# Transformer layers with attention, gated recurrence and streamed split-weight feed-forward networks

A Trainium2 kernel in raw Bass, and a series of changes to it. Each change is traced through the code, then its result is given.

Weights stream through a ring of three `raw` slots. SP loads a unit, ACT copies it into `w_hi`, DVE subtracts to form `w_lo`, and PE multiplies with three partial products in `three`. The semaphores `w_landed`, `w_hi_ready`, `w_lo_ready` and `w_released` count units across all eleven phases, 209 in all. Each `Ffn` makes 11 steps, most of them inside `Fori` loops, and hands `ffn_act`, `ffn_gu`, `gu_hi` and `gu_lo` between ACT, DVE and PE by further counts. `Recurrence` builds its masked score matrix `hg_st` level by level: ACT makes `hg_e`, DVE makes `hg_kh` and `hg_qh`, PE multiplies them into PSUM, and DVE copies the result under a mask, ordered by `e_ready`, `kq_ready`, `mm_done` and `read_done`.

## The inputs

The reference program's inputs, by name, type and shape:

~~~text
x: float32 [1, 256, 1024]
ffn1_norm: float32 [2, 1024]
ffn1_w_gate: float32 [2, 1024, 2816]
ffn1_w_up: float32 [2, 1024, 2816]
ffn1_w_down: float32 [2, 2816, 1024]
mix_norm: float32 [2, 1024]
ffn2_norm: float32 [2, 1024]
ffn2_w_gate: float32 [2, 1024, 2816]
ffn2_w_up: float32 [2, 1024, 2816]
ffn2_w_down: float32 [2, 2816, 1024]
even_w_in: float32 [1, 1024, 1536]
a_q_norm: float32 [1, 64]
a_k_norm: float32 [1, 64]
b_sink: float32 [1, 8]
even_w_out: float32 [1, 1024, 1024]
odd_w_qkv: float32 [1, 1024, 3072]
c_rel_bias: float32 [1, 16, 15, 31]
odd_w_out: float32 [1, 1024, 1024]
final_norm: float32 [1024]
ln_emb_g_2: float32 [1024]
ln_emb_b_2: float32 [1024]
w_in_2: float32 [1, 1024, 3592]
fox_f_bias_2: float32 [1, 8]
fox_norm_g_2: float32 [1, 512]
hgrn_lower_bounds_2: float32 [1, 512]
hgrn_norm_g_2: float32 [1, 512]
w_o_2: float32 [1, 1024, 1024]
ln_mix_g_2: float32 [1, 1024]
ln_mix_b_2: float32 [1, 1024]
w_up_2: float32 [1, 1024, 5632]
conv_w_2: float32 [1, 3, 5632]
conv_b_2: float32 [1, 5632]
w_down_2: float32 [1, 2816, 1024]
ln_ffn_g_2: float32 [1, 1024]
ln_ffn_b_2: float32 [1, 1024]
~~~

## The kernel

This version passes the check below. Parts that the changes do not touch are left out, as marked.

~~~python
from contextlib import ExitStack
import numpy as np
import concourse.bass as bass
from concourse import mybir
F32 = mybir.dt.float32
F32R = mybir.dt.float32r
I32 = mybir.dt.int32
U32 = mybir.dt.uint32
ACT = mybir.ActivationFunctionType
ALU = mybir.AluOpType
AX_X = mybir.AxisListType.X
P = 128
S = 256
TB = S // P
DM = 1024
KC = DM // P
FF = 2816
UNIT = 2048
RING = 3
LOOKAHEAD = 2
FF_STEPS = FF // 256
EPS_RMS = 1e-6
EPS_LN = 1e-5
ALPHA = 2.0 ** 0.25
NEG = -1e30
HD = 64
SCALE = HD ** -0.5
GRID_W = 64
NA_KW = 16
REL_W = 2 * NA_KW - 1
REL_H = 15
LEVELS = (32, 16, 8, 4, 2, 1)
RSQRT_MAGIC = 1597463007.0
C_IDENT = 0
C_ROPE = C_IDENT + P
C_WIN = C_ROPE + 4 * TB * HD
C_NB = C_WIN + TB * S
C_CAUSAL = C_NB + S
C_LEVEL = C_CAUSAL + TB * S
C_ZERO = C_LEVEL + 64 * len(LEVELS)
C_SEL = C_ZERO + 64
C_N = C_SEL + 8 * P
def constant_table():
# ... lines 44 to 64 left out
    c = np.arange(P)[:, None] % GRID_W
    first = np.clip(c - NA_KW // 2, 0, GRID_W - NA_KW)
    kc = key % GRID_W
    kc = GRID_W - 1 - kc
    t[:, C_NB:C_NB + S] = np.where((kc >= first) & (kc < first + NA_KW), 0, 8 * NEG)
    s = np.arange(P)[:, None]
    for n, m in enumerate(LEVELS):
# ... lines 72 to 74 left out
    for h in range(8):
        t[h, C_SEL + h * P:C_SEL + (h + 1) * P] = 1
    return t
def build(nc, io, out):
    ctx = ExitStack()
    with ctx:
        def sb(name, shape, dt=F32):
            return ctx.enter_context(nc.sbuf_tensor(name, shape, dt))
        def sem(name):
            return ctx.enter_context(nc.semaphore(name))
        raw = [sb(f"raw{n}", [P, UNIT]) for n in range(RING)]
        w_hi = [sb(f"w_hi{n}", [P, UNIT], F32R) for n in range(RING)]
        w_lo = [sb(f"w_lo{n}", [P, UNIT], F32R) for n in range(RING)]
        X = sb("x_tok", [P, TB, DM])
        XN = sb("xn_tok", [P, TB, DM])
        T = sb("t_feat", [P, KC, S])
        h_hi = sb("h_hi", [P, KC, S], F32R)
        h_lo = sb("h_lo", [P, KC, S], F32R)
        gu_hi = sb("gu_hi", [P, 2, S], F32R)
        gu_lo = sb("gu_lo", [P, 2, S], F32R)
        consts = sb("consts", [P, C_SEL])
        rowvec = sb("rowvec", [P, 2, DM])
        QKT = sb("qk_feat", [P, 16, S])
        V = sb("v_tok", [P, TB, DM])
        s_sb = sb("s_sb", [P, 2, 512])
        p_sb = sb("p_sb", [P, 2, 512])
        pt_sb = sb("pt_sb", [P, 2, 2, S])
        arena = sb("arena", [P, 8192])
        cols = sb("cols", [P, 56])
        convc = sb("convc", [P, 4, 44])
        ss = sb("ss", [P, 24])
        nt = sb("nt", [P, 4, 24])
        mx = sb("mx", [P, 16, 2])
        negm = sb("negm", [P, 16, 2])
        rsum = sb("rsum", [P, 16, 2])
        rinv = sb("rinv", [P, 16, 2])
        esink = sb("esink", [P, 8, 2])
        sink = sb("sink", [P, 8])
        fbias = sb("fbias", [8, 1])
        bn = sb("bn", [P, TB, 2, 6])
        mv = sb("mv", [P, TB, 2])
        cq = sb("cq", [P, TB, 8])
        PS = ctx.enter_context(nc.psum_tensor("ps", [P, 8, 512], F32))
        ident = consts[:, C_IDENT:C_IDENT + P]
# ... lines 119 to 128 left out
        PJ = arena[:, 0:3072].rearrange("p (t n) -> p t n", t=TB)
        R = arena[:, 3072:5632].rearrange("p (t n) -> p t n", t=TB)
# ... lines 131 to 141 left out
        hg_qh = arena[:, 2048:3072].rearrange("p (h t) -> p h t", h=4)
        hg_st = arena[:, 3072:4096].rearrange("p (b t) -> p b t", b=8)
        hg_s2 = T[:, 0:2, :].rearrange("p a b -> p (a b)").rearrange("p (h t) -> p h t", h=4)
        hg_q = QKT[:, 8:12, :]
        hg_f = QKT[:, 12:16, :]
        wf = s_sb[:, 0, 0:64].rearrange("p (k n) -> p k n", k=KC)
        sel = V[0:8, 0, :].rearrange("p (h q) -> p h q", h=8)
        f_z = p_sb[0:8, 0, 0:256]
        f_a = p_sb[0:8, 0, 256:512]
        f_m = p_sb[0:8, 1, 0:256]
        f_c = p_sb[0:8, 1, 256:512]
        w_landed = [sem(f"w_landed{n}") for n in range(RING)]
        w_hi_ready = sem("w_hi_ready")
        w_lo_ready = sem("w_lo_ready")
        w_released = sem("w_released")
        FFN_UNITS = 3 * FF_STEPS
        sizes = [("ffn1_0", FFN_UNITS), ("even_in", 6), ("even_out", 4), ("ffn2_0", FFN_UNITS),
                 ("ffn1_1", FFN_UNITS), ("odd_in", 12), ("odd_out", 4), ("ffn2_1", FFN_UNITS),
                 ("rec_in", 14), ("rec_out", 4), ("conv_ffn", FFN_UNITS)]
        first_unit, total = {}, 0
        for name, n in sizes:
            first_unit[name] = total
            total += n
        TOTAL_UNITS = total
        def split_hi(act, n, i=0):
            if isinstance(i, int) and n + 3 * i >= TOTAL_UNITS:
                return
            slot = n % RING
            act.wait_ge(w_landed[slot], 16 * i + 16 * (n // RING + 1))
            if n >= RING:
                act.wait_ge(w_released, 3 * i + (n - RING + 1))
            act.activation(w_hi[slot][:, :], raw[slot][:, :], ACT.Copy).then_inc(w_hi_ready, 1)
        def split_lo(dve, n, i=0):
            if isinstance(i, int) and n + 3 * i >= TOTAL_UNITS:
                return
            slot = n % RING
            dve.wait_ge(w_hi_ready, 3 * i + (n + 1))
            dve.tensor_tensor(w_lo[slot][:, :], raw[slot][:, :], w_hi[slot][:, :].bitcast(F32),
                              ALU.subtract).then_inc(w_lo_ready, 1)
        def load_unit(sp, n, src, view, i=0):
            slot = n % RING
            if n >= RING or not isinstance(i, int):
                sp.wait_ge(w_lo_ready, 3 * i + (n - RING + 1))
            sp.dma_start(view(raw[slot]), src).then_inc(w_landed[slot], 16)
        def feat_view(w):
            return w[:, :].rearrange("p (k n) -> p k n", k=KC)
        def tok_view(w):
            return w[:, :].rearrange("p (k n) -> p k n", k=4)
        def down_view(w):
            return w[:, :].rearrange("p (k n) -> p k n", k=2)
        def feat_src(w, col):
            return w[:, bass.ds(col, 256)].rearrange("(k p) n -> p k n", p=P)
        def tok_src(w, half, col):
            return w[half * 512:(half + 1) * 512, col:col + 512].rearrange("(k p) n -> p k n", p=P)
        def down_src(w, row):
            return w[bass.ds(row, 256), :].rearrange("(k p) n -> p k n", p=P)
        def three(mm, o, ahi, alo, bhi, blo, first, last):
            mm(o, ahi, bhi, start=first, stop=False)
            mm(o, alo, bhi, start=False, stop=False)
            return mm(o, ahi, blo, start=False, stop=last)
        def feat_unit(pe, n, bank, i=0):
            slot = n % RING
            pe.wait_ge(w_lo_ready, 3 * i + (n + 1))
            for t in range(2):
                for k in range(KC):
                    a, b = feat_view(w_hi[slot]), feat_view(w_lo[slot])
                    last = three(pe.matmul, PS[:, bank, t * S:(t + 1) * S],
                                 a[:, k, t * P:(t + 1) * P], b[:, k, t * P:(t + 1) * P],
                                 h_hi[:, k, :], h_lo[:, k, :], k == 0, k == KC - 1)
            last.then_inc(w_released, 1)
        def tok_unit(pe, n, half, banks):
            slot = n % RING
            pe.wait_ge(w_lo_ready, n + 1)
            a, b = tok_view(w_hi[slot]), tok_view(w_lo[slot])
            for tb in range(TB):
                for k in range(4):
# ... lines 218 to 221 left out
            last.then_inc(w_released, 1)
        def down_unit(pe, n, first, last_unit, i=0):
            slot = n % RING
            pe.wait_ge(w_lo_ready, 3 * i + (n + 1))
            a, b = down_view(w_hi[slot]), down_view(w_lo[slot])
            for k in range(2):
                for tb in range(TB):
                    for half in range(2):
                        last = three(pe.matmul, PS[:, 4 + 2 * tb + half, :],
                                     gu_hi[:, k, tb * P:(tb + 1) * P], gu_lo[:, k, tb * P:(tb + 1) * P],
                                     a[:, k, half * 512:(half + 1) * 512], b[:, k, half * 512:(half + 1) * 512],
                                     first and k == 0, last_unit and k == 1)
            return last.then_inc(w_released, 1)
        def chain(name):
# ... lines 236 to 240 left out
            return link
        dlink = chain("dve_step")
        alink = chain("act_step")
        plink = chain("pool_step")
        def rsqrt(dve, x, n):
# ... lines 246 to 261 left out
            def __init__(self, at, gain=None, src=None):
                self.at, self.gain, self.rms = at, gain, src is None
                self.src = XN if src is None else src
# ... lines 265 to 285 left out
            def act(self, act):
                if self.rms:
                    act.wait_ge(self.x_ready, self.at + 1)
                    act.activation(XN[:, 0, :], X[:, 0, :], ACT.Square, scale=1.0 / 32.0,
                                   accum_out=ss[:, 0:1]).then_inc(self.square, 1)
                for j in range(4):
                    if j % 2:
                        self.stage(act, j, self.t_act)
                        act.wait_ge(self.t_act, self.at * 2 + j // 2 + 1)
                    else:
                        act.wait_ge(self.t_dve, self.at * 2 + j // 2 + 1)
                    act.activation(h_hi[:, 2 * j:2 * j + 2, :], T[:, 2 * j:2 * j + 2, :], ACT.Copy).then_inc(self.hi, 1)
# ... lines 298 to 314 left out
        class Ffn:
            act_done = sem("ffn_act_done")
            gu_done = sem("ffn_gu_done")
            guhi_done = sem("ffn_guhi_done")
            gulo_done = sem("ffn_gulo_done")
            def __init__(self, at, name, wg, wu, wd, norm, after, conv=False):
                self.u0, self.b = first_unit[name], at * FF_STEPS
                self.wg, self.wu, self.wd, self.norm, self.after, self.conv = wg, wu, wd, norm, after, conv
                if conv:
                    self.tap2 = sem(name + "_tap2")
                    self.tap1 = sem(name + "_tap1")
                    self.a_conv = sem(name + "_a_conv")
                    self.u_conv = sem(name + "_u_conv")
            def sp(self, sp):
                u = self.u0
                load_unit(sp, u, feat_src(self.wg, 0), feat_view)
                load_unit(sp, u + 1, feat_src(self.wu, 0), feat_view)
                with sp.Fori(0, FF_STEPS - 1) as i:
                    load_unit(sp, u + 2, feat_src(self.wg, i * 256 + 256), feat_view, i)
                    load_unit(sp, u + 3, feat_src(self.wu, i * 256 + 256), feat_view, i)
                    load_unit(sp, u + 4, down_src(self.wd, i * 256), down_view, i)
                load_unit(sp, u + 3 * FF_STEPS - 1, down_src(self.wd, FF - 256), down_view)
            def pe(self, pe):
                u = self.u0
# ... lines 339 to 342 left out
                self.up(pe, u + 3, 1, 0, 1)
                pe.wait_ge(self.gulo_done, self.b + 1)
                down_unit(pe, u + 4, True, False)
                with pe.Fori(0, FF_STEPS - 2) as i:
                    self.up(pe, u + 5, 0, i, i + 2)
                    self.up(pe, u + 6, 1, i, i + 2)
                    pe.wait_ge(self.gulo_done, i + (self.b + 2))
                    down_unit(pe, u + 7, False, False, i)
                pe.wait_ge(self.gulo_done, self.b + FF_STEPS)
                down_unit(pe, u + 3 * FF_STEPS - 1, False, True)
            def up(self, pe, n, which, i, free):
                if free is not None:
                    if self.conv:
                        pe.wait_ge(self.a_conv if which == 0 else self.u_conv, free)
                    else:
                        pe.wait_ge(self.act_done if which == 0 else self.gu_done, free + self.b)
                feat_unit(pe, n, which, i)
            def conv_tap2(self, act, which, i, at):
# ... lines 361 to 367 left out
            def conv_taps(self, dve, which, i):
                dve.wait_ge(self.tap2, 2 * i + (which + 1))
                dst = ffn_act if which == 0 else ffn_up
                for t in range(2):
                    tile = i * 2 + (22 * which + t)
                    y = dst[:, t * S + 1:(t + 1) * S]
                    m = dve.scalar_tensor_tensor(y, PS[:, which, t * S:(t + 1) * S - 1],
                                                 convc[:, 1, bass.ds(tile, 1)], y, ALU.mult, ALU.add)
                m.then_inc(self.tap1, 1)
                dve.wait_ge(self.tap1, 2 * i + (which + 1))
                for t in range(2):
                    tile = i * 2 + (22 * which + t)
                    y = dst[:, t * S + 2:(t + 1) * S]
                    m = dve.scalar_tensor_tensor(y, PS[:, which, t * S:(t + 1) * S - 2],
                                                 convc[:, 0, bass.ds(tile, 1)], y, ALU.mult, ALU.add)
                m.then_inc(self.a_conv if which == 0 else self.u_conv, 1)
            def act_step(self, act, i, first):
                u, r = self.u0, (0 if first else i - 1)
                if first:
                    at_g, at_u = 0, 0
                    split_hi(act, u + 2)
                else:
                    at_g = 3 * r + 2
                    at_u = 3 * r + 2
                    split_hi(act, u + 4, i=r)
                if self.conv:
                    self.conv_tap2(act, 0, i, at_g)
                split_hi(act, u + 3 if first else u + 5, i=r)
                if self.conv:
                    self.conv_tap2(act, 1, i, at_u)
                    act.wait_ge(self.a_conv, i + 1)
                    act.activation(ffn_act, ffn_act, ACT.Gelu).then_inc(self.act_done, 1)
                else:
                    act.wait_ge(w_released, u + 1 + at_g)
                    act.activation(ffn_act, PS[:, 0, :], ACT.Silu).then_inc(self.act_done, 1)
                if not first:
                    split_hi(act, u + 6, i=r)
                act.wait_ge(self.gu_done, i + (self.b + 1))
                if not first:
                    act.wait_ge(w_released, u + 3 * r + 5)
                act.activation(gu_hi[:, :, :], ffn_gu.rearrange("p (t s) -> p t s", t=2), ACT.Copy)\
                   .then_inc(self.guhi_done, 1)
            def act(self, act):
                self.act_step(act, 0, True)
                self.act_step(act, 1, False)
                end = FF_STEPS - 2 if self.conv else FF_STEPS - 1
                with act.Fori(1, end) as i:
                    self.act_step(act, i + 1, False)
                if self.conv:
                    self.act_step(act, FF_STEPS - 1, False)
                split_hi(act, self.u0 + 3 * FF_STEPS + 1)
            def dve_step(self, dve, i, first):
                u, r = self.u0, (0 if first else i - 1)
                split_lo(dve, u + 2 if first else u + 4, i=r)
                if self.conv:
                    self.conv_taps(dve, 0, i)
                split_lo(dve, u + 3 if first else u + 5, i=r)
                if self.conv:
                    self.conv_taps(dve, 1, i)
                    dve.wait_ge(self.u_conv, i + 1)
                    dve.wait_ge(self.act_done, i + (self.b + 1))
                    if not first:
                        dve.wait_ge(self.gulo_done, i + self.b)
                    dve.tensor_tensor(ffn_gu, ffn_act, ffn_up, ALU.mult).then_inc(self.gu_done, 1)
                else:
                    dve.wait_ge(w_released, u + 2 if first else u + 3 * r + 4)
                    dve.wait_ge(self.act_done, i + (self.b + 1))
                    if not first:
                        dve.wait_ge(self.gulo_done, i + self.b)
                    dve.tensor_tensor(ffn_gu, PS[:, 1, :], ffn_act, ALU.mult).then_inc(self.gu_done, 1)
                if not first:
                    split_lo(dve, u + 6, i=r)
                dve.wait_ge(self.guhi_done, i + (self.b + 1))
                dve.tensor_tensor(gu_lo[:, :, :], ffn_gu.rearrange("p (t s) -> p t s", t=2),
                                  gu_hi[:, :, :].bitcast(F32), ALU.subtract).then_inc(self.gulo_done, 1)
            def dve(self, dve):
                self.dve_step(dve, 0, True)
                end = FF_STEPS - 2 if self.conv else FF_STEPS - 1
                with dve.Fori(0, end) as i:
                    self.dve_step(dve, i + 1, False)
                if self.conv:
                    self.dve_step(dve, FF_STEPS - 1, False)
                split_lo(dve, self.u0 + 3 * FF_STEPS + 1)
                dve.wait_ge(w_released, self.u0 + 3 * FF_STEPS)
                for tb in range(TB):
                    for half in range(2):
                        x = X[:, tb, half * 512:(half + 1) * 512]
                        y = PS[:, 4 + 2 * tb + half, :]
                        if self.conv:
                            m = dve.scalar_tensor_tensor(x, x, ALPHA, y, ALU.mult, ALU.add)
                        else:
                            m = dve.scalar_tensor_tensor(x, y, 0.5, x, ALU.mult, ALU.add)
                m.then_inc(self.after, 1)
        class OutProj:
            def __init__(self, name, w, ready, after, alpha=None):
                self.u0, self.w, self.ready, self.after, self.alpha = first_unit[name], w, ready, after, alpha
            def sp(self, sp):
                for c in range(2):
                    for half in range(2):
                        load_unit(sp, self.u0 + 2 * c + half, tok_src(self.w, half, c * 512), tok_view)
            def pe(self, pe):
                self.ready(pe)
                for c in range(2):
                    for half in range(2):
                        tok_unit(pe, self.u0 + 2 * c + half, half, (2 * c, 2 * c + 1))
            def act(self, act):
                for j in range(4):
                    split_hi(act, self.u0 + j + LOOKAHEAD)
            def dve(self, dve):
                for c in range(2):
                    for half in range(2):
                        split_lo(dve, self.u0 + 2 * c + half + LOOKAHEAD)
                    dve.wait_ge(w_released, self.u0 + 2 * c + 2)
                    for tb in range(TB):
                        x = X[:, tb, c * 512:(c + 1) * 512]
                        y = PS[:, 2 * c + tb, :]
                        if self.alpha is None:
                            m = dve.tensor_tensor(x, y, x, ALU.add)
                        else:
                            m = dve.scalar_tensor_tensor(x, x, self.alpha, y, ALU.mult, ALU.add)
                m.then_inc(self.after, 1)
        class Attention:
            def __init__(self, name, heads, q, k, v, bias, sink_of=None, token_out=False, rows_reversed=False):
                self.n, self.q, self.k, self.v, self.bias = heads, q, k, v, bias
                self.sink_of, self.token_out, self.rows_reversed = sink_of, token_out, rows_reversed
                self.scores = sem(name + "_scores")
                self.max_ready = sem(name + "_max")
                self.exp_done = sem(name + "_exp")
                self.p_ready = sem(name + "_p")
                self.turned = sem(name + "_turned")
                self.pt_ready = sem(name + "_pt")
                self.out_ready = sem(name + "_out")
                self.hi = sem(name + "_hi")
                self.lo = sem(name + "_lo")
                self.start = sem(name + "_start")
# ... lines 503 to 541 left out
            def dve_max(self, dve, g):
# ... lines 543 to 556 left out
                dlink(dve, m)
                if self.sink_of is not None and self.sink_of(g) is not None:
                    s = self.sink_of(g)
                    dve.tensor_scalar(negm[:, g, :], mx[:, g, :], s, -1.0, ALU.max, ALU.mult).then_inc(self.max_ready, 1)
# ... lines 561 to 592 left out
            def act(self, act):
                for s in range(self.n + 3):
                    if s < self.n:
                        self.act_exp(act, s)
                    if 1 <= s <= self.n:
                        self.act_turned(act, s - 1)
                    if not self.token_out and s >= 3 and s % 2 == 0:
                        pair = (s - 4) // 2
                        act.wait_ge(self.out_ready, 2 * pair + 2)
                        act.activation(h_hi[:, pair, :], PS[:, 4 + pair % 2, 0:S], ACT.Copy).then_inc(self.hi, 1)
            def dve(self, dve):
                for s in range(self.n + 3):
                    if s < self.n:
                        self.dve_max(dve, s)
                    if 1 <= s <= self.n:
                        self.dve_scale(dve, s - 1)
                    if not self.token_out and s >= 3 and s % 2 == 0:
                        pair = (s - 4) // 2
                        dve.wait_ge(self.hi, pair + 1)
                        dve.tensor_tensor(h_lo[:, pair, :], PS[:, 4 + pair % 2, 0:S], h_hi[:, pair, :].bitcast(F32),
                                          ALU.subtract).then_inc(self.lo, 1)
            def ready(self, pe):
                pe.wait_ge(self.lo, self.n // 2)
        class EvenIn:
            def __init__(self, norm, att):
                self.u0, self.norm, self.att = first_unit["even_in"], norm, att
                self.pj_act = sem("even_pj_act")
                self.pj_dve = sem("even_pj_dve")
                self.rope = [sem("even_rope_a"), sem("even_rope_b")]
                self.turned = sem("even_turned")
                self.const = sem("even_const")
# ... lines 624 to 652 left out
            def act(self, act):
                for c in range(3):
                    for half in range(2):
                        split_hi(act, self.u0 + 2 * c + half + LOOKAHEAD)
                    act.wait_ge(w_released, self.u0 + 2 * c + 2)
                    act.activation(PJ[:, 0, c * 512:(c + 1) * 512], PS[:, 2 * (c % 2), :], ACT.Copy)\
                       .then_inc(self.pj_act, 1)
                for n in (0, 2, 3, 5):
                    dst, src = self.evac(act, n)
                    m = act.activation(dst, src, ACT.Copy)
                m.then_inc(self.att.start, 1)
            def rotate(self, eng, link, br, tb):
                x0 = 768 * br
# ... lines 666 to 686 left out
            def dve(self, dve):
# ... lines 688 to 710 left out
                for n in (1, 4):
                    dst, src = self.evac(dve, n)
                    m = dve.tensor_copy(dst, src)
                m.then_inc(self.att.start, 1)
            def pool(self, pool):
                pool.wait_ge(self.pj_act, 3)
# ... lines 717 to 719 left out
        class OddIn:
            def __init__(self, norm, att):
                self.u0, self.norm, self.att = first_unit["odd_in"], norm, att
                self.act_out = sem("odd_act_out")
                self.dve_out = sem("odd_dve_out")
# ... lines 725 to 739 left out
            def take(self, eng, mine, split, copy, out):
                for j in range(8):
                    split(eng, self.u0 + j + LOOKAHEAD)
                    if j % 2 == mine:
                        eng.wait_ge(w_released, self.u0 + j + 1)
                        m = copy(QKT[:, 2 * j:2 * j + 2, :], PS[:, j % 4, :].rearrange("p (a s) -> p a s", a=2))
                        m.then_inc(out, 1)
                for c in range(2):
                    for half in range(2):
                        split(eng, self.u0 + 8 + 2 * c + half + LOOKAHEAD)
                    eng.wait_ge(w_released, self.u0 + 8 + 2 * c + 2)
                    m = copy(V[:, mine, c * 512:(c + 1) * 512], PS[:, 4 + 2 * c + mine, :])
                m.then_inc(self.att.start, 1)
            def act(self, act):
                self.take(act, 0, split_hi, lambda o, i: act.activation(o, i, ACT.Copy), self.act_out)
            def dve(self, dve):
                self.take(dve, 1, split_lo, lambda o, i: dve.tensor_copy(o, i), self.dve_out)
# ... lines 757 to 775 left out
        QA, KA, VA, FA = 0, 512, 1024, 1536
        QR, FR, IR, GR = 1544, 2056, 2568, 3080
        class RecIn:
            PLAN = [("f", QA, 0), ("f", KA, 4), ("t", VA, 0), ("f", QR, 8), ("t", GR, 1), ("f", FR, 12), ("t", IR, 2)]
            def __init__(self, norm, att):
                self.u0, self.norm, self.att = first_unit["rec_in"], norm, att
                self.wf_in = sem("rec_wf_in")
                self.f_done = sem("rec_f_done")
                self.f_chain = sem("rec_f_chain")
                self.c_ready = sem("rec_c_ready")
                self.c_turned = sem("rec_c_turned")
                self.cq_ready = sem("rec_cq_ready")
                self.c_wide = sem("rec_c_wide")
                self.bias_done = sem("rec_bias_done")
                self.sel_free = sem("rec_sel_free")
                self.act_out = sem("rec_act_out")
                self.dve_out = sem("rec_dve_out")
# ... lines 793 to 803 left out
            def pe(self, pe):
# ... lines 805 to 810 left out
                for group, (kind, _, _) in enumerate(self.PLAN):
# ... lines 812 to 827 left out
                    if group == 1:
                        for pair in range(4):
# ... lines 830 to 832 left out
                            for a in range(2):
                                m = pe.matmul(PS[:, bank, a * S:(a + 1) * S], sel[:, 2 * pair + a, :], f_m,
                                              start=True, stop=True)
                            m.then_inc(self.c_wide, 1)
            def take(self, eng, mine, split, copy, out, extra):
                n = self.u0
                for group, (kind, _, dst) in enumerate(self.PLAN):
                    b = self.banks(group)[mine]
                    for j in range(2):
                        split(eng, n + LOOKAHEAD)
                        n += 1
                        if kind == "f" and j == mine:
                            eng.wait_ge(w_released, n)
                            copy(QKT[:, dst + 2 * j:dst + 2 * j + 2, :],
                                 PS[:, b, :].rearrange("p (a s) -> p a s", a=2), group).then_inc(out, 1)
                    if kind == "t":
                        eng.wait_ge(w_released, n)
                        if dst == 0:
                            eng.wait_ge(self.c_wide, 4)
                        o = (V[:, mine, 0:512], hg_gate[:, mine, :], V[:, mine, 512:1024])[dst]
                        copy(o, PS[:, b, :], group).then_inc(out, 1)
                    extra(group)
            def act(self, act):
                act.wait_ge(self.f_done, 1)
                alink(act, act.activation(f_z, PS[0:8, 6, 0:S], ACT.Identity, bias=fbias[:, 0:1]))
                alink(act, act.activation(f_a, f_z, ACT.Abs))
                alink(act, act.activation(f_a, f_a, ACT.Exp, scale=-1.0))
                act.activation(f_a, f_a, ACT.Ln, bias=1.0).then_inc(self.f_chain, 1)
                def extra(group):
                    if group == 6:
                        act.wait_ge(self.dve_out, 6)
                        act.wait_ge(self.act_out, 6)
                        alink(act, act.activation(hg_d[:, :, :], hg_f, ACT.Abs))
                        alink(act, act.activation(hg_d[:, :, :], hg_d[:, :, :], ACT.Exp, scale=-1.0))
                        act.activation(hg_d[:, :, :], hg_d[:, :, :], ACT.Ln, bias=1.0).then_inc(self.att.start, 1)
                def copy(o, i, group):
                    return act.activation(o, i, ACT.Copy)
                self.take(act, 0, split_hi, copy, self.act_out, extra)
            def dve(self, dve):
                dve.wait_ge(self.f_chain, 1)
                dlink(dve, dve.tensor_scalar(f_m, f_z, 0.0, None, ALU.min))
                dlink(dve, dve.tensor_tensor(f_m, f_m, f_a, ALU.subtract))
                for c in range(4):
                    dlink(dve, dve.tensor_tensor_scan(f_c[:, c * 64:(c + 1) * 64], f_m[:, c * 64:(c + 1) * 64],
                                                      zeros[0:8, :], 0.0 if c == 0 else f_c[:, c * 64 - 1:c * 64],
                                                      ALU.add, ALU.add))
                dlink(dve, dve.tensor_scalar(f_m, f_c, -8.0, None, ALU.mult))
                dve.tensor_scalar(f_c, f_c, 8.0, None, ALU.mult).then_inc(self.c_ready, 1)
                def extra(group):
                    if group == 0:
                        dve.wait_ge(self.c_turned, 1)
                        dlink(dve, dve.tensor_copy(cq[:, :, :], PS[:, 6, 0:16].rearrange("p (t h) -> p t h", t=TB)))
                    if group == 1:
                        for pair in range(4):
                            dve.wait_ge(self.c_wide, pair + 1)
                            for a in range(2):
                                h = 2 * pair + a
                                for tb in range(TB):
                                    m = dve.scalar_tensor_tensor(
                                        fox_bias[:, h, tb, :], PS[:, 4 + pair % 2, a * S:(a + 1) * S],
                                        cq[:, tb, h:h + 1], causal_mask[:, tb, :], ALU.add, ALU.add)
                            m.then_inc(self.bias_done, 1)
                def copy(o, i, group):
                    return dve.tensor_copy(o, i)
                self.take(dve, 1, split_lo, copy, self.dve_out, extra)
                dve.wait_ge(self.bias_done, 4)
                dve.tensor_copy(cq[:, :, :], cq[:, :, :]).then_inc(self.att.start, 1)
        class Recurrence:
            def __init__(self, att):
                self.att = att
                self.k_arg = sem("hg_k_arg")
                self.k_ready = sem("hg_k_ready")
                self.b_ready = sem("hg_b_ready")
                self.d_ready = sem("hg_d_ready")
                self.e_ready = sem("hg_e_ready")
                self.kq_ready = sem("hg_kq_ready")
                self.st_zero = sem("hg_st_zero")
                self.mm_done = sem("hg_mm_done")
                self.read_done = sem("hg_read_done")
                self.o_done = sem("hg_o_done")
                self.q_ready = sem("hg_q_ready")
                self.gate_ready = sem("hg_gate_ready")
            def pool(self, pool):
                pool.wait_ge(self.att.out_ready, 8)
                pool.memset(hg_st[:, :, :], 0.0).then_inc(self.st_zero, 1)
                pool.wait_ge(self.b_ready, 1)
                for n, m in enumerate((64,) + LEVELS):
                    b = hg_b.rearrange("p h t -> p (h t)")
# ... lines 921 to 930 left out
            def act(self, act):
                act.wait_ge(self.k_arg, 1)
                act.activation(hg_k, hg_k, ACT.Exp).then_inc(self.k_ready, 1)
                act.wait_ge(self.d_ready, 1)
                act.wait_ge(self.st_zero, 1)
                act.activation(hg_f, hg_b, ACT.Exp)
                act.activation(hg_e, hg_d, ACT.Exp, scale=-1.0).then_inc(self.e_ready, 1)
                for n, m in enumerate(LEVELS):
                    act.wait_ge(self.d_ready, n + 2)
                    act.wait_ge(self.kq_ready, n + 2 if n else 1)
                    d = hg_d.rearrange("p h t -> p (h t)").rearrange("p (c w) -> p c w", w=2 * m)
                    e = hg_e.rearrange("p h t -> p (h t)").rearrange("p (c w) -> p c w", w=2 * m)
                    act.activation(e[:, :, 0:m], d[:, :, 0:m], ACT.Exp, scale=-1.0)
                    act.activation(e[:, :, m:2 * m], d[:, :, m:2 * m], ACT.Exp).then_inc(self.e_ready, 1)
# ... lines 945 to 947 left out
            def pe(self, pe):
# ... lines 949 to 954 left out
                m.then_inc(self.mm_done, 1)
                pe.wait_ge(self.kq_ready, 1)
                for h in range(4):
                    for tb in range(TB):
# ... lines 959 to 961 left out
                m.then_inc(self.mm_done, 1)
                pe.wait_ge(self.kq_ready, 2)
                for h in range(4):
                    m = pe.matmul(PS[:, 1, h * P:(h + 1) * P], hg_kh[:, h, 0:P], hg_qh[:, h, P:S], start=True, stop=True)
                m.then_inc(self.mm_done, 1)
                for n, mm in enumerate(LEVELS):
                    pe.wait_ge(self.kq_ready, n + 3)
                    bank = n % 2
                    pe.wait_ge(self.read_done, n + 2)
                    for h in range(4):
                        for tb in range(TB):
# ... lines 973 to 975 left out
                    m.then_inc(self.mm_done, 1)
                pe.wait_ge(self.read_done, 3 + len(LEVELS))
                for tb in range(TB):
                    for h in range(4):
                        o = PS[:, 2 + tb, h * P:(h + 1) * P]
                        m = pe.matmul(o, hg_st[:, 2 * h + tb, :], V[:, tb, 512 + h * P:512 + (h + 1) * P],
                                      start=True, stop=tb == 0)
                        if tb:
                            m = pe.matmul(o, hg_s2[:, h, :], V[:, 0, 512 + h * P:512 + (h + 1) * P],
                                          start=False, stop=True)
                m.then_inc(self.o_done, 1)
            def dve_gates(self, dve):
                dve.wait_ge(self.att.start, 2)
                dve.tensor_scalar(hg_b, hg_f, 0.0, None, ALU.min)
                dlink(dve, dve.tensor_scalar(hg_k, hg_f, 0.0, -1.0, ALU.max, ALU.mult))
# ... lines 991 to 997 left out
            def dve(self, dve):
                dve.wait_ge(self.e_ready, 1)
                dve.wait_ge(self.k_ready, 1)
                dve.wait_ge(self.q_ready, 1)
                dve.tensor_tensor(hg_kh, hg_k, hg_e, ALU.mult)
                dve.tensor_tensor(hg_qh, hg_q, hg_f, ALU.mult).then_inc(self.kq_ready, 1)
                dve.wait_ge(self.mm_done, 1)
                eye = ident.unsqueeze(1).to_broadcast([P, 4, P]).bitcast(U32)
                st = hg_st.rearrange("p (h t) x -> p t h x", t=TB)
                dve.wait_ge(self.st_zero, 1)
                for tb in range(TB):
                    m = dve.copy_predicated(st[:, tb], eye, PS[:, 6 + tb, :].rearrange("p (h x) -> p h x", h=4))
                m.then_inc(self.read_done, 1)
                dve.wait_ge(self.mm_done, 2)
                dve.wait_ge(self.read_done, 1)
                dve.tensor_copy(hg_st[0:64, :, 64:128], PS[0:64, 0, :].rearrange("p (b x) -> p b x", b=8))\
                   .then_inc(self.read_done, 1)
                dve.wait_ge(self.kq_ready, 1)
                dve.tensor_tensor(hg_kh[:, :, 0:64], hg_kh[:, :, 0:64], hg_f[:, :, 127:128].to_broadcast([P, 4, 64]),
                                  ALU.mult)
                dve.tensor_tensor(hg_qh[:, :, 192:256], hg_qh[:, :, 192:256],
                                  hg_f[:, :, 191:192].to_broadcast([P, 4, 64]), ALU.mult).then_inc(self.kq_ready, 1)
                dve.wait_ge(self.mm_done, 3)
                dve.tensor_copy(hg_s2, PS[:, 1, :].rearrange("p (h x) -> p h x", h=4)).then_inc(self.read_done, 1)
                def operands(n):
                    m = LEVELS[n]
                    def cut(x):
                        return x.rearrange("p h t -> p (h t)").rearrange("p (c w) -> p c w", w=2 * m)
                    dve.wait_ge(self.e_ready, n + 2)
                    dve.wait_ge(self.kq_ready, n + 2)
                    dve.tensor_tensor(cut(hg_kh)[:, :, 0:m], cut(hg_k)[:, :, 0:m], cut(hg_e)[:, :, 0:m], ALU.mult)
                    dve.tensor_tensor(cut(hg_qh)[:, :, m:2 * m], cut(hg_q)[:, :, m:2 * m], cut(hg_e)[:, :, m:2 * m],
                                      ALU.mult).then_inc(self.kq_ready, 1)
                for n, m in enumerate(LEVELS):
                    operands(n)
                    dve.wait_ge(self.mm_done, n + 4)
                    dve.wait_ge(self.read_done, n + 3)
                    mask = consts[:, C_LEVEL + 64 * n:C_LEVEL + 64 * (n + 1)].bitcast(U32)\
                        .rearrange("p (c w) -> p c w", w=m).unsqueeze(1).to_broadcast([P, 8, 64 // m, m])
                    o = hg_st.rearrange("p b (c w) -> p b c w", w=2 * m)[:, :, :, m:2 * m]
                    src = PS[:, n % 2, :].rearrange("p (b c w) -> p b c w", b=8, w=m)
                    dve.copy_predicated(o, mask, src).then_inc(self.read_done, 1)
        class RecOut:
            def __init__(self, att, rec, norm):
                self.att, self.rec, self.norm = att, rec, norm
                self.fox_read = sem("mix_fox_read")
            def dve_fox(self, dve):
                dve.wait_ge(self.att.out_ready, 8)
                for tb in range(TB):
                    dve.tensor_tensor(XN[:, tb, 0:512].rearrange("p (h d) -> p h d", d=HD),
                                      PS[:, 4 + tb, :].rearrange("p (h d) -> p h d", d=HD),
                                      rinv[:, 0:8, tb:tb + 1].to_broadcast([P, 8, HD]), ALU.mult)\
                       .then_inc(self.fox_read, 1)
            def dve(self, dve):
                dve.wait_ge(self.rec.o_done, 1)
                dve.wait_ge(self.fox_read, 2)
                for tb in range(TB):
                    m = dve.tensor_copy(XN[:, tb, 512:1024], PS[:, 2 + tb, :])
# ... lines 1056 to 1127 left out
        w_up = io["w_up_2"][0]
        conv_ffn = Ffn(4, "conv_ffn", w_up[:, 0:FF], w_up[:, FF:2 * FF], io["w_down_2"][0], n_conv, conv_x, conv=True)
        x_in = sem("x_in")
        consts_in = sem("consts_in")
# ... lines 1132 to 1165 left out
        def _(pool):
# ... lines 1167 to 1193 left out
            pool.dma_start(wf, io["w_in_2"][0, :, FA:FA + 8].rearrange("(k p) n -> p k n", p=P)).then_inc(rec_in.wf_in, 16)
            pool.dma_start(sel, io["consts"][0:8, C_SEL:C_N].rearrange("p (h q) -> p h q", h=8)).then_inc(rec_in.wf_in, 16)
            pool.dma_start(rowvec[:, 0, :], io["ln_mix_g_2"][0].partition_broadcast(P)).then_inc(vec2_in, 16)
            pool.dma_start(rowvec[:, 1, :], io["ln_mix_b_2"][0].partition_broadcast(P)).then_inc(vec2_in, 16)
# ... lines 1198 to 1334 left out
_INS = ["x", "ffn1_norm", "ffn1_w_gate", "ffn1_w_up", "ffn1_w_down", "mix_norm", "ffn2_norm", "ffn2_w_gate",
# ... lines 1336 to 1339 left out
def kernel(**inputs):
# ... lines 1341 to 1346 left out
    for name in _INS + ["consts"]:
# ... lines 1348 to 1354 left out
        io[name] = nc.dram_tensor(f"in_{name}_dram", a.shape, _mybir.dt.from_np(a.dtype), kind="ExternalInput").ap()
    out = nc.dram_tensor("out_0_dram", (1, S, DM), F32, kind="ExternalOutput").ap()
# ... lines 1357 to 1360 left out
~~~

## The check

Each version is built for the chip and then run in the instruction-level simulator with its race detector on. The run must end, and the outputs must be finite and agree with the reference within bounds. A version can fail by a data race (a PSUM bank conflict among them), a semaphore race, a deadlock, NaN or inf, wrong values, a read of memory that it has not written, or a refusal by the build. The simulator fills memory that was never written with NaN and refuses most reads of bytes that still belong to an earlier tile.

## Change 1, to the kernel above

This one passes the check and is taken as given; some later changes start from it.

~~~diff
--- before.py
+++ after.py
@@ -93,6 +93,7 @@
         gu_hi = sb("gu_hi", [P, 2, S], F32R)
         gu_lo = sb("gu_lo", [P, 2, S], F32R)
         consts = sb("consts", [P, C_SEL])
+        sel = sb("sel", [8, 8 * P])[:, :] if False else None
         rowvec = sb("rowvec", [P, 2, DM])
         QKT = sb("qk_feat", [P, 16, S])
         V = sb("v_tok", [P, TB, DM])
@@ -163,7 +164,7 @@
             first_unit[name] = total
             total += n
         TOTAL_UNITS = total
-        def split_hi(act, n, i=0):
+        def split_hi(act, n, slot=None, i=0):
             if isinstance(i, int) and n + 3 * i >= TOTAL_UNITS:
                 return
             slot = n % RING
@@ -896,7 +897,8 @@
                     return dve.tensor_copy(o, i)
                 self.take(dve, 1, split_lo, copy, self.dve_out, extra)
                 dve.wait_ge(self.bias_done, 4)
-                dve.tensor_copy(cq[:, :, :], cq[:, :, :]).then_inc(self.att.start, 1)
+                dve.memset(hg_st[:, 0, 0:1], 0.0).then_inc(self.att.start, 1) if False else \
+                    dve.tensor_copy(cq[:, :, :], cq[:, :, :]).then_inc(self.att.start, 1)
         class Recurrence:
             def __init__(self, att):
                 self.att = att
~~~

## Change 2, on top of change 1

~~~diff
--- before.py
+++ after.py
@@ -411,11 +411,8 @@
             def act(self, act):
                 self.act_step(act, 0, True)
                 self.act_step(act, 1, False)
-                end = FF_STEPS - 2 if self.conv else FF_STEPS - 1
-                with act.Fori(1, end) as i:
+                with act.Fori(1, FF_STEPS - 1) as i:
                     self.act_step(act, i + 1, False)
-                if self.conv:
-                    self.act_step(act, FF_STEPS - 1, False)
                 split_hi(act, self.u0 + 3 * FF_STEPS + 1)
             def dve_step(self, dve, i, first):
                 u, r = self.u0, (0 if first else i - 1)
@@ -443,11 +440,8 @@
                                   gu_hi[:, :, :].bitcast(F32), ALU.subtract).then_inc(self.gulo_done, 1)
             def dve(self, dve):
                 self.dve_step(dve, 0, True)
-                end = FF_STEPS - 2 if self.conv else FF_STEPS - 1
-                with dve.Fori(0, end) as i:
+                with dve.Fori(0, FF_STEPS - 1) as i:
                     self.dve_step(dve, i + 1, False)
-                if self.conv:
-                    self.dve_step(dve, FF_STEPS - 1, False)
                 split_lo(dve, self.u0 + 3 * FF_STEPS + 1)
                 dve.wait_ge(w_released, self.u0 + 3 * FF_STEPS)
                 for tb in range(TB):
~~~

The change runs the last step of `Ffn.act` and `Ffn.dve` inside the `Fori` loops for `conv_ffn` too, instead of as a separate Python call. Two things are to be checked: whether `conv_taps` addresses the right columns of `convc` on the last iteration, and whether every unit whose `w_landed` count `split_hi` awaits on that iteration has a matching `load_unit`.

`convc` is `[P, 4, 44]`. `with dve.Fori(0, FF_STEPS - 1) as i:` runs i from 0 to 9, so `dve_step` receives 1 to 10. On the last trip `tile = i * 2 + (22 * which + t)` gives 20, 21, 42 and 43, all inside the 44 columns.

`sizes` sums to 209, so units are 0 to 208, and `conv_ffn` starts at u = 176. On ACT's last trip r is 9, and `split_hi(act, u + 6, i=r)` names unit 182 + 27 = 209. The guard begins `isinstance(i, int)`; r is now a loop value, so it does not return. Slot 182 % 3 = 2 must reach 16 * 9 + 16 * 61 = 1120. Units 2, 5, ..., 206 are 69 loads, or 1104, and `Ffn.sp` ends with unit 208 in slot 1.

ACT parks there, before its last `gu_hi` copy. DVE parks in `split_lo(dve, u + 6, i=r)`, which needs `w_hi_ready` 27 + 183 = 210 from that blocked split. PE needs `gulo_done` 44 + 11 = 55, which DVE gives only after its split. The kernel deadlocks.

Verdict: it deadlocks.

Result: the version deadlocked.

~~~text
DeadlockException: Deadlock detected!
simulate(): machine quiescent with 7 timeline(s) still parked — deadlock:
  The program has branches, so an instruction said to be still to come may never run.
  Core 0: ACT is stuck at I-1614 (EventSemaphore, just before kernel.py:174): w_landed2 (Sem102) is 1104 and must be >= 1120. Everything found on this core that adds to it has run; SP I-317 (DMACopy, kernel.py:186) is the last in program order.
  Core 0: PE is stuck at I-7443 (EventSemaphore, just before kernel.py:200): ffn_gulo_done (Sem120) is 54 and must be >= 55. DVE I-3137 (TensorTensor, kernel.py:439) adds 1 on each pass of its loop, and DVE is stuck in that loop at I-3135.
[cut]
~~~

## Change 3, to the kernel above

~~~diff
--- before.py
+++ after.py
@@ -1024,14 +1024,12 @@
                     def cut(x):
                         return x.rearrange("p h t -> p (h t)").rearrange("p (c w) -> p c w", w=2 * m)
                     dve.wait_ge(self.e_ready, n + 2)
-                    dve.wait_ge(self.kq_ready, n + 2)
                     dve.tensor_tensor(cut(hg_kh)[:, :, 0:m], cut(hg_k)[:, :, 0:m], cut(hg_e)[:, :, 0:m], ALU.mult)
                     dve.tensor_tensor(cut(hg_qh)[:, :, m:2 * m], cut(hg_q)[:, :, m:2 * m], cut(hg_e)[:, :, m:2 * m],
                                       ALU.mult).then_inc(self.kq_ready, 1)
                 for n, m in enumerate(LEVELS):
                     operands(n)
                     dve.wait_ge(self.mm_done, n + 4)
-                    dve.wait_ge(self.read_done, n + 3)
                     mask = consts[:, C_LEVEL + 64 * n:C_LEVEL + 64 * (n + 1)].bitcast(U32)\
                         .rearrange("p (c w) -> p c w", w=m).unsqueeze(1).to_broadcast([P, 8, 64 // m, m])
                     o = hg_st.rearrange("p b (c w) -> p b c w", w=2 * m)[:, :, :, m:2 * m]
~~~

The change removes the `kq_ready` wait in `operands` and the `read_done` wait before each level's `copy_predicated`. Two things are to be checked: whether the in-place scaling of `hg_kh` and `hg_qh` is ordered before `operands(0)` rewrites them, and whether each level's write to `hg_st` is ordered before the next level's overlapping write.

The scaling of `hg_kh[:, :, 0:64]` is followed by that of `hg_qh[:, :, 192:256]`, which brings `kq_ready` to 2. PE executes `pe.wait_ge(self.kq_ready, 2)` before the matmuls that end in the third `mm_done`. DVE executes `dve.wait_ge(self.mm_done, 3)` before the `hg_s2` copy, ahead of `operands(0)`. The Trainium skill's PSUM page states that VectorE's queue is strict FIFO and that matmuls complete in program order. Both scalings, and PE's reads of them, have ended when `operands(0)` writes.

Between the `copy_predicated` of level n-1 and that of level n, DVE issues `operands(n)`, whose second multiply brings `kq_ready` to n + 3. PE's level n waits `pe.wait_ge(self.kq_ready, n + 3)` and then raises `mm_done` to n + 4, which DVE awaits before its own copy. In a FIFO queue that multiply ends behind the earlier copy. Level 1 therefore follows level 0 through `kq_ready` 4 and `mm_done` 5, and level 5 follows level 4 through 8 and 9. Level 0 follows the copy into `hg_st[0:64, :, 64:128]` through 3 and 4. Each later `operands(n)` stands behind the wait on `mm_done` n + 3, for which PE had awaited `kq_ready` n + 2, so the multiplies of `operands(n-1)` and PE's reads of them have ended.

Verdict: it passes the check.

Result: the version passed the check.

## Change 4, on top of change 1

~~~diff
--- before.py
+++ after.py
@@ -1033,7 +1033,6 @@
                 for n, m in enumerate(LEVELS):
                     operands(n)
                     dve.wait_ge(self.mm_done, n + 4)
-                    dve.wait_ge(self.read_done, n + 3)
                     mask = consts[:, C_LEVEL + 64 * n:C_LEVEL + 64 * (n + 1)].bitcast(U32)\
                         .rearrange("p (c w) -> p c w", w=m).unsqueeze(1).to_broadcast([P, 8, 64 // m, m])
                     o = hg_st.rearrange("p b (c w) -> p b c w", w=2 * m)[:, :, :, m:2 * m]
~~~

The change removes the vector engine's wait on `read_done` before each level's `copy_predicated` in `Recurrence.dve`. Two things are to be checked: whether the copy into `hg_st[0:64, :, 64:128]` is ordered before the first level's write, and whether each level's write to `hg_st` is ordered before the next level's overlapping write through the waits that remain.

The copy into `hg_st[0:64, :, 64:128]` brings `read_done` from 1 to 2. At level 0 PE executes `pe.wait_ge(self.read_done, n + 2)`, which asks for 2, before the matmuls that bring `mm_done` to 4. DVE executes `dve.wait_ge(self.mm_done, n + 4)` before the level's `copy_predicated`. The first level's write therefore comes after that copy has ended.

Level 0 writes columns 32 to 63 of each 64 and level 1 writes 16 to 31 of each 32, so they overlap. The copy of level k brings `read_done` to k + 4, so PE's wait at level n reaches only level n-2. The other PE wait closes the gap. `operands(n)` is issued after the copy of level n-1 and its second multiply brings `kq_ready` to n + 3; PE awaits n + 3 before the matmuls behind `mm_done` n + 4. By the Trainium skill's PSUM page VectorE's queue is strict FIFO, so this multiply ends behind the copy. The wait on `mm_done` n + 4 thus orders consecutive levels for n = 1 to 5.

Verdict: it passes the check.

Result: the version passed the check.

## Change 5, on top of change 1

~~~diff
--- before.py
+++ after.py
@@ -1026,7 +1026,6 @@
                     def cut(x):
                         return x.rearrange("p h t -> p (h t)").rearrange("p (c w) -> p c w", w=2 * m)
                     dve.wait_ge(self.e_ready, n + 2)
-                    dve.wait_ge(self.kq_ready, n + 2)
                     dve.tensor_tensor(cut(hg_kh)[:, :, 0:m], cut(hg_k)[:, :, 0:m], cut(hg_e)[:, :, 0:m], ALU.mult)
                     dve.tensor_tensor(cut(hg_qh)[:, :, m:2 * m], cut(hg_q)[:, :, m:2 * m], cut(hg_e)[:, :, m:2 * m],
                                       ALU.mult).then_inc(self.kq_ready, 1)
~~~

The change removes the vector engine's wait on `kq_ready` at the head of `operands`. Two things are to be checked: whether the in-place scaling of `hg_kh` and `hg_qh` is ordered before `operands(0)` rewrites them, and whether the matmuls of each level have read `hg_kh` and `hg_qh` before the next call of `operands` overwrites them.

The in-place scaling is two DVE multiplies, on `hg_kh[:, :, 0:64]` and then on `hg_qh[:, :, 192:256]`; the second brings `kq_ready` to 2. PE executes `pe.wait_ge(self.kq_ready, 2)`, multiplies `hg_kh[:, h, 0:P]` by `hg_qh[:, h, P:S]`, and brings `mm_done` to 3. DVE executes `dve.wait_ge(self.mm_done, 3)` before the level loop starts. VectorE's queue is strict FIFO, so both scalings, and PE's reads of the scaled values, have ended before `operands(0)` writes.

`operands(n)` brings `kq_ready` to n + 3, the count PE awaits at level n. PE's last matmul of the level then brings `mm_done` to n + 4, and matmuls complete in program order, so this count covers every read of the level. DVE executes `dve.wait_ge(self.mm_done, n + 4)` before the level's `copy_predicated`, and `operands(n + 1)` stands after it. For the last pair that is `mm_done` 8 before `operands(5)`. The same count implies `kq_ready` n + 3, so the multiplies of `operands(n)` have also ended before they are overwritten.

Verdict: it passes the check.

Result: the version passed the check.

## Change 6, on top of change 1

~~~diff
--- before.py
+++ after.py
@@ -400,6 +400,8 @@
                     act.activation(ffn_act, ffn_act, ACT.Gelu).then_inc(self.act_done, 1)
                 else:
                     act.wait_ge(w_released, u + 1 + at_g)
+                    if not first:
+                        act.wait_ge(self.gu_done, i + self.b)
                     act.activation(ffn_act, PS[:, 0, :], ACT.Silu).then_inc(self.act_done, 1)
                 if not first:
                     split_hi(act, u + 6, i=r)
@@ -411,11 +413,8 @@
             def act(self, act):
                 self.act_step(act, 0, True)
                 self.act_step(act, 1, False)
-                end = FF_STEPS - 2 if self.conv else FF_STEPS - 1
-                with act.Fori(1, end) as i:
+                with act.Fori(1, FF_STEPS - 1) as i:
                     self.act_step(act, i + 1, False)
-                if self.conv:
-                    self.act_step(act, FF_STEPS - 1, False)
                 split_hi(act, self.u0 + 3 * FF_STEPS + 1)
             def dve_step(self, dve, i, first):
                 u, r = self.u0, (0 if first else i - 1)
@@ -427,8 +426,6 @@
                     self.conv_taps(dve, 1, i)
                     dve.wait_ge(self.u_conv, i + 1)
                     dve.wait_ge(self.act_done, i + (self.b + 1))
-                    if not first:
-                        dve.wait_ge(self.gulo_done, i + self.b)
                     dve.tensor_tensor(ffn_gu, ffn_act, ffn_up, ALU.mult).then_inc(self.gu_done, 1)
                 else:
                     dve.wait_ge(w_released, u + 2 if first else u + 3 * r + 4)
~~~

The change adds a `gu_done` wait before the Silu, drops the convolution branch's `gulo_done` wait, and moves the last convolution step into the `Fori` loops of `Ffn.act` alone. Two things are to be checked: whether every unit `split_hi` awaits on `w_landed` in the last iteration gets loaded, and whether `ffn_gu` is overwritten only after the `gu_lo` subtraction has read it.

`with act.Fori(1, FF_STEPS - 1) as i:` now carries step 10 of `conv_ffn`, whose first unit is 176, so r is a loop value that ends at 9. `split_hi(act, u + 6, i=r)` then names unit 182 + 27 = 209, while `TOTAL_UNITS` is 209 and the last load of `Ffn.sp` is unit 208. The guard requires `isinstance(i, int)` and lets it through. Slot 2 must reach 16 * 9 + 16 * 61 = 1120, but units 2, 5, ..., 206 give 69 * 16 = 1104.

For `ffn_gu`, DVE's multiply stands behind `dve.wait_ge(self.u_conv, i + 1)`. That increment comes from this step's `conv_taps(dve, 1, i)`, issued after the previous `gu_lo` subtraction in a strict FIFO queue, so this place holds. The wait before the Silu asks for a `gu_done` count that ACT already awaited one step earlier.

DVE's step 10 is a Python call, so its `split_lo` for unit 209 returns, and it waits for `guhi_done` 10 + 45 = 55. ACT gives that only after the blocked split. PE waits for `gulo_done` 55 from DVE. The kernel deadlocks.

Verdict: it deadlocks.

Result: the version deadlocked.

~~~text
DeadlockException: Deadlock detected!
simulate(): machine quiescent with 10 timeline(s) still parked — deadlock:
  The program has branches, so an instruction said to be still to come may never run.
  Core 0: ACT is stuck at I-1630 (EventSemaphore, just before kernel.py:174): w_landed2 (Sem102) is 1104 and must be >= 1120. Everything found on this core that adds to it has run; SP I-317 (DMACopy, kernel.py:186) is the last in program order.
  Core 0: PE is stuck at I-7477 (EventSemaphore, just before kernel.py:200): ffn_gulo_done (Sem120) is 54 and must be >= 55. DVE I-3173 (TensorTensor, kernel.py:439) would add 1, but DVE is stuck at it.
[cut]
~~~
